# A change to a kernel

A Trainium2 kernel in Tile. Each change is traced through the code before it is run; then its result is given, and at the end why.

## The inputs

From the reference program:

~~~python
D_MODEL = 1024
BATCH = 1
SEQ = 256
DEPTH = 2
HEAD_DIM = 64
N_HEADS_A = 8
N_KV_A = 2
HPG_A = N_HEADS_A // N_KV_A
N_HEADS_B = 8
N_HEADS = N_HEADS_A + N_HEADS_B
WIDTH_A = N_HEADS_A * HEAD_DIM
WIDTH_B = N_HEADS_B * HEAD_DIM
MIX_WIDTH = WIDTH_A + WIDTH_B
KV_A = N_KV_A * HEAD_DIM
IN_SPLITS = (WIDTH_A, KV_A, KV_A, KV_A, KV_A, KV_A, KV_A, N_HEADS_A * 3, WIDTH_B, WIDTH_B, WIDTH_B)
IN_WIDTH = sum(IN_SPLITS)
CMP_LEN = 32
CMP_STRIDE = 16
CMP_HIDDEN = 256
SEL_BLOCK = 64
SEL_TOPK = 16
WIN_A = 512
NSA_QBLOCK = 64
DIL_PAIRS = ((128, 1), (512, 4), (2048, 16))
N_BUCKETS = 32
MAX_DISTANCE = 2048
D_FF = 2816
N_EXPERTS = 8
TOP_K = 2
D_FF_EXPERT = 3584
MOE_CHUNK = 256
RMS_EPS = 1e-6
NEG = -1e30
SCALE = HEAD_DIM ** -0.5
kernel_name = 'hymba_nsa_dilated_moe_trunk'
_drawn_inputs = setup_inputs
def setup_inputs(seed: int = 0) -> dict:
    key = jax.random.key(seed)
    k = jax.random.split(key, 24)
    n_dense = (DEPTH + 1) // 2
    n_moe = DEPTH // 2
    def nrm(kk, shape, scale):
        return jax.random.normal(kk, shape, jnp.float32) * scale
    def gain(kk, shape):
        return 1.0 + 0.02 * jax.random.normal(kk, shape, jnp.float32)
    return {
        'x': nrm(k[0], (BATCH, SEQ, D_MODEL), 1.0),
        'rel_bias': nrm(k[1], (N_BUCKETS, N_HEADS), 0.5),
        'attn_norm': gain(k[2], (DEPTH, D_MODEL)),
        'w_in': nrm(k[3], (DEPTH, D_MODEL, IN_WIDTH), D_MODEL ** -0.5),
        'nsa_q_norm': gain(k[4], (DEPTH, HEAD_DIM)),
        'nsa_k_norm': gain(k[5], (DEPTH, 3, HEAD_DIM)),
        'cmp_pos': nrm(k[6], (DEPTH, 2, CMP_LEN, HEAD_DIM), 0.1),
        'cmp_w1': nrm(k[7], (DEPTH, 2, CMP_LEN * HEAD_DIM, CMP_HIDDEN), (CMP_LEN * HEAD_DIM) ** -0.5),
        'cmp_b1': nrm(k[8], (DEPTH, 2, CMP_HIDDEN), 0.01),
        'cmp_w2': nrm(k[9], (DEPTH, 2, CMP_HIDDEN, HEAD_DIM), CMP_HIDDEN ** -0.5),
        'dil_q_norm': gain(k[10], (DEPTH, HEAD_DIM)),
        'dil_k_norm': gain(k[11], (DEPTH, HEAD_DIM)),
        'out_norm': gain(k[12], (DEPTH, MIX_WIDTH)),
        'w_out': nrm(k[13], (DEPTH, MIX_WIDTH, D_MODEL), MIX_WIDTH ** -0.5),
        'ffn_norm': gain(k[14], (DEPTH, D_MODEL)),
        'ffn_w_gate': nrm(k[15], (n_dense, D_MODEL, D_FF), D_MODEL ** -0.5),
        'ffn_w_up': nrm(k[16], (n_dense, D_MODEL, D_FF), D_MODEL ** -0.5),
        'ffn_w_down': nrm(k[17], (n_dense, D_FF, D_MODEL), D_FF ** -0.5),
        'router_w': nrm(k[18], (n_moe, D_MODEL, N_EXPERTS), D_MODEL ** -0.5),
        'exp_w_gate': nrm(k[19], (n_moe, N_EXPERTS, D_MODEL, D_FF_EXPERT), D_MODEL ** -0.5),
        'exp_w_up': nrm(k[20], (n_moe, N_EXPERTS, D_MODEL, D_FF_EXPERT), D_MODEL ** -0.5),
        'exp_w_down': nrm(k[21], (n_moe, N_EXPERTS, D_FF_EXPERT, D_MODEL), D_FF_EXPERT ** -0.5),
    }
def setup_inputs(seed=0):
    import zlib
    import numpy as np
    out = dict(_drawn_inputs(seed))
    spreads = {}
    factors = {'nsa_k_norm': 3.559, 'cmp_b1': 3.361, 'dil_q_norm': 2.712, 'dil_k_norm': 3.335}
    for name, (base, spread) in spreads.items():
        noise = np.random.default_rng([zlib.crc32(name.encode()), seed]).standard_normal(out[name].shape)
        drawn = base * np.exp(spread * noise) if base else spread * noise
        out[name] = jnp.asarray(drawn.astype(out[name].dtype))
    for name, factor in factors.items():
        out[name] = (out[name] * factor).astype(out[name].dtype)
    return out
~~~

## The kernel

This version passes the check below. Parts that the changes do not touch are left out, as marked.

~~~python
import math
from contextlib import ExitStack
import numpy as np
import concourse.bass as bass
import concourse.tile as tile
from concourse import mybir
from concourse._compat import with_exitstack
F32 = mybir.dt.float32
F32R = mybir.dt.float32r
BF16 = mybir.dt.bfloat16
I32 = mybir.dt.int32
U32 = mybir.dt.uint32
AF = mybir.ActivationFunctionType
ALU = mybir.AluOpType
AX = mybir.AxisListType
PSUM = bass.MemoryType.PSUM
DRAM = bass.MemoryType.DRAM
S = 256
NT = 2
D = 1024
KD = 8
# ... lines 22 to 25 left out
NE = 8
# ... lines 27 to 30 left out
W_A = 1304
GELU_C = math.sqrt(2.0 / math.pi)
C_ID, C_TRI, C_IOTA, C_BDM, C_VALID, C_END = 0, 128, 256, 386, 394, 396
R_AN, R_FN, R_ON, R_POS, R_B1, R_END = 0, 16, 32, 48, 112, 120
W1_AFTER = 0
MM, TR, ACC = 3, 2, 2
COMPRESS_FIRST = False
# ... lines 38 to 44 stand in the diff
        self.nc, self.specs, self.plain = nc, specs, plain
        self.raw_pool, self.part_pool = raw_pool, part_pool
        self.n_raw, self.n_part = n_raw, n_part
        self.raw = {}
        self.spare = {}
        self.ready = []
        self.loaded = self.used = 0
    def load(self, upto):
        while self.loaded < min(upto, len(self.specs)):
            src, nk, w = self.specs[self.loaded]
            if self.loaded in self.spare:
                t = self.raw_pool.tile([128, 2048], F32, name="raw", tag=self.spare[self.loaded])
            else:
                t = self.raw_pool.tile([128, 2048], F32, name="raw", tag="raw", bufs=self.n_raw)
# ... lines 59 to 61 left out
    def take_raw(self, i):
        self.load(i + 1)
        _, nk, w = self.specs[i]
        return self.raw.pop(i)[:, :nk * w].rearrange("p (k w) -> p k w", w=w)
    def next_raw(self):
        while self.used in self.plain:
            self.used += 1
        raw = self.take_raw(self.used)
        _, nk, w = self.specs[self.used]
# ... lines 71 to 75 left out
    def take(self):
        raw, nk, w = self.next_raw()
        out = []
        step = max(1, 1024 // w // 2 * 2)
        for k in range(0, nk, step):
            m = min(step, nk - k)
            src = raw[:, k:k + m, :].rearrange("p k w -> p (k w)")
            hi = self.part_pool.tile([128, 1024], F32R, name="whi", tag="whi", bufs=self.n_part)
            lo = self.part_pool.tile([128, 1024], F32R, name="wlo", tag="wlo", bufs=self.n_part)
            self.parts(src, hi[:, :m * w], lo[:, :m * w])
            out += [(hi[:, i * w:(i + 1) * w], lo[:, i * w:(i + 1) * w]) for i in range(m)]
        return out
class Flow:
# ... lines 89 to 93 left out
    def hi(self):
        ws = self.ws
        if ws.used < len(ws.specs):
            raw, nk, w = ws.next_raw()
            src = raw.rearrange("p k w -> p (k w)")
            hi = self.pool.tile([128, 2048], F32R, name="whi", tag="ehi", bufs=N_HI)
            ws.nc.scalar.activation(hi, src, AF.Copy)
            self.his.append((src, hi, nk, w))
# ... lines 102 to 109 left out
    def take(self):
        return self.full.pop(0)
@with_exitstack
def trunk_kernel(ctx: ExitStack, tc: tile.TileContext, T: dict, out: bass.AP):
    nc = tc.nc
    pe, act, dve, pool, sp = nc.tensor, nc.scalar, nc.vector, nc.gpsimd, nc.sync
    const = ctx.enter_context(tc.tile_pool(name="const", bufs=1))
    main = ctx.enter_context(tc.tile_pool(name="main", bufs=1))
    ps = ctx.enter_context(tc.tile_pool(name="ps", bufs=2, space=PSUM))
    dram = ctx.enter_context(tc.tile_pool(name="dram", bufs=1, space=DRAM))
    def bank(tag, bufs, name):
        return ps.tile([128, 512], F32, name=name, tag=tag, bufs=bufs)
    def mm_bank(name):
        return bank("mm", MM, name)
    def tr_bank(name):
        return bank("tr", TR, name)
    def cmp_bank(name):
        return bank("cmp", 1, name)
# ... lines 128 to 140 left out
    for l in range(L):
        w = T["w_in"][l]
        for c0, cw in A_CHUNKS:
            cols(w, 0, 4, c0, cw)
            cols(w, 4, 4, c0, cw)
        for i, (c0, cw) in enumerate(B_CHUNKS):
# ... lines 147 to 158 left out
        if l % 2 == 0:
# ... lines 160 to 163 left out
            for c0 in (0, 512):
                for k0 in range(0, KFF, 4):
                    cols(T["ffn_w_down"][l // 2], k0, min(4, KFF - k0), c0, 512)
        else:
            seq = [(e, c) for e in range(NE) for c in range(len(MOE_CHUNKS))]
            first = len(specs)
            for i in range(len(seq) + 1):
# ... lines 171 to 173 left out
                        cols(w, 0, 4, c * 512, 512)
                        cols(w, 4, 4, c * 512, 512)
                if i > 0:
                    pe_, pc = seq[i - 1]
                    for r0 in (0, 2):
# ... lines 179 to 185 stand in the diff
    sp.dma_start(out=vec0, in_=T["attn_norm"].rearrange("l (k p) -> (l k) p", p=128))
    cc = const.tile([128, C_END], F32, name="cc")
    sp.dma_start(out=cc, in_=T["c_pack"])
    for c in range(2):
        for t in range(NT):
            f = slice(c * 512, (c + 1) * 512)
            sp.dma_start(out=h[t][:, f], in_=T["x"][0, t * 128:(t + 1) * 128, f])
# ... lines 193 to 196 left out
    iota = cc[:, C_IOTA:C_IOTA + NE]
    slot = cc[:, C_IOTA + 1:C_IOTA + 129]
# ... lines 199 to 208 left out
    def column(row, n=1):
        first = R_FN if row >= R_FN else R_AN
        return vectors[first][:, row - first:row - first + n]
    def gain(row, l, k):
        return column(row + l * KD + k)
    def late_constants():
        vec1 = const.tile([R_END - R_FN, 128], F32, name="vec1")
        for row, end, v in ((R_FN, R_ON, T["ffn_norm"].rearrange("l (k p) -> (l k) p", p=128)),
                            (R_ON, R_POS, T["out_norm"].rearrange("l (k p) -> (l k) p", p=128)),
                            (R_POS, R_B1, T["cmp_pos"].rearrange("l v (q r) d -> (l v q) (r d)", r=2)),
                            (R_B1, R_END, T["cmp_b1"].rearrange("l v (u p) -> (l v u) p", p=128))):
# ... lines 220 to 235 left out
        hg = const.tile([128, 12], F32, name="hg")
# ... lines 237 to 242 left out
    before = const.tile([128, 128], BF16, name="before")
# ... lines 244 to 254 left out
        sp.dma_start(out=scr, in_=rv)
# ... lines 256 to 262 left out
        for _ in range(3):
# ... lines 264 to 277 left out
    def split_psum(hi, lo, src, scale=None):
        if scale is None:
            act.activation(hi, src, AF.Copy)
            dve.tensor_tensor(out=lo, in0=src, in1=hi.bitcast(F32), op=ALU.subtract)
        else:
            act.activation(hi, src, AF.Copy, scale=scale)
            dve.scalar_tensor_tensor(out=lo, in0=src, scalar=scale, in1=hi.bitcast(F32),
                                     op0=ALU.mult, op1=ALU.subtract)
# ... lines 286 to 298 left out
    def turn_h(c0, cw, ht):
        for k in range(c0 // 128, (c0 + cw) // 128, 2):
# ... lines 301 to 305 left out
            dst = ht[:, k:k + 2, :].rearrange("p k t -> p (k t)")
# ... lines 307 to 310 left out
    def residual(c0, cw, y, scale=None):
# ... lines 312 to 318 left out
        hi = main.tile([128, KD, S], F32R, name="uhi", tag="uhi")
        lo = main.tile([128, KD, S], F32R, name="ulo", tag="ulo")
# ... lines 321 to 328 left out
    def product3(dst, xh, xl, wh, wl, first, last):
        pe.matmul(dst, xh, wh, start=first, stop=False)
        pe.matmul(dst, xl, wh, start=False, stop=False)
        pe.matmul(dst, xh, wl, start=False, stop=last)
    def dense(dst, hi, lo, cw):
        for half in range(2):
# ... lines 335 to 338 left out
    def attention(l, apool, hi, lo, following):
# ... lines 340 to 350 left out
        sp.dma_start(out=tb, in_=bass.AP(tensor=a0.tensor, offset=8 * 512 + 128, ap=[[1, 128], [512, 8], [1, 256]]))
        def back_to_front(tbl, hd, x0, n, step=1):
            last = tbl.shape[-1] - 1 - x0
            return tbl[:, hd, last:(last - n * step if last >= n * step else None):-step]
        rs = row_rstd(h, D, "h")
        qv = main.tile([128, 2, NT, 512], F32, name="qv", tag="x7")
        qa, vb = qv[:, 0], qv[:, 1]
        pa = main.tile([128, NT, W_A - 512], F32, name="pa", tag="x6")
        pb = main.tile([128, NT, 1024], F32, name="pb", tag="x5")
        def project(c0, cw, off=0):
            dst = [mm_bank("pj") for _ in range(NT)]
# ... lines 362 to 366 left out
        def head_rstd(src, n, name, scale=None):
            ss = apool.tile([128, NT, n], F32, name="hss", tag="hss_" + name)
            for t in range(NT):
                sq = apool.tile([128, 512], F32, name="sq", tag="sq", bufs=SQ)
                for i, v in enumerate(src[t]):
                    w = v.shape[-1]
                    act.activation(sq[:, i * w:(i + 1) * w], v, AF.Square,
                                   scale=1.0 if scale is None else scale[:, t:t + 1])
                dve.tensor_reduce(out=ss[:, t, :], in_=sq[:, :n * HD].rearrange("p (n d) -> p n d", d=HD),
                                  axis=AX.X, op=ALU.add)
# ... lines 377 to 380 left out
        def norm_heads(dst, pj, c0, name, paired=False):
            r = head_rstd([[dst[t]] for t in range(NT)], 8, name, rs)
            for t in range(NT):
                o = pj[:, t, c0:c0 + 512]
                if paired:
                    dve.tensor_tensor(out=o.rearrange("p (i g d) -> p g i d", g=2, d=HD),
                                      in0=dst[t].rearrange("p (g i d) -> p g i d", g=2, d=HD),
                                      in1=r[:, t, :].rearrange("p (g i) -> p g i", g=2).unsqueeze(3)
                                      .to_broadcast([128, 2, 4, HD]), op=ALU.mult)
                else:
                    dve.tensor_tensor(out=o.rearrange("p (i d) -> p i d", d=HD),
                                      in0=dst[t].rearrange("p (i d) -> p i d", d=HD),
                                      in1=r[:, t, :].unsqueeze(2).to_broadcast([128, 8, HD]), op=ALU.mult)
        def norm_keys():
            k = [[pa[:, t, 256:384], pa[:, t, 512:640]] for t in range(NT)]
            r = head_rstd(k, 4, "ka")
            for t in range(NT):
                for i in range(2):
# ... lines 399 to 405 stand in the diff
                for j in range(m):
# ... lines 407 to 417 stand in the diff
            nj = t + 1
            def front(u, k):
                b = banks[k % len(banks)]("sc")
                ns = apool.tile([128, 512], F32, name="ns", tag="ns", bufs=2)
                mn = apool.tile([128, 4], F32, name="mn", tag="mn", bufs=3)
                scores(b, u)
                for i, (hd, _, _, den) in enumerate(u):
                    c = slice(i * J, (i + 1) * J)
                    dve.tensor_tensor_reduce(ns[:, c], b[:, c], back_to_front(tbl[hd // 4], hd % 4, x0, J), 1.0, 3.0e38,
                                             ALU.add, ALU.min, mn[:, i:i + 1])
                    act.activation(ns[:, c], ns[:, c], AF.Exp, bias=mn[:, i:i + 1], scale=-1.0,
# ... lines 429 to 445 left out
            for k, u in enumerate(units):
                _, ns = front(u, k)
# ... lines 448 to 450 left out
        def combine(o, den, t, br):
# ... lines 452 to 459 left out
            dst = oa[:, t, :]
            if br != 1:
                dst = main.tile([128, 512], F32, name="part", tag="junk")
# ... lines 463 to 473 left out
        def compress(kv):
# ... lines 475 to 477 left out
            for v in range(2):
                for g in range(2):
                    x = b[:, 2 * v + g, 0:120].rearrange("p (n q) -> p q n", q=8)
                    pos = column(R_POS + l * 32 + v * 16, 16)
# ... lines 482 to 501 left out
            x, y, th, ge = [gelu[:, i] for i in range(4)]
# ... lines 503 to 539 left out
        def compressed(t, qh, ql, kct, bd):
# ... lines 541 to 546 left out
            x0 = 31 + 128 * (1 - t)
            for g in range(2):
                c = slice(g * 4, g * 4 + 4)
                dve.tensor_tensor(out=cs[:, c, :], in0=b[:, :, g, 0:NCMP],
                                  in1=back_to_front(ta[g], slice(0, 4), x0, NCMP, 16), op=ALU.add)
            mn = apool.tile([128, 8], F32, name="cmn", tag="cmn")
            dve.tensor_reduce(out=mn, in_=cs, axis=AX.X, op=ALU.min)
            dve.tensor_tensor(out=cs, in0=cs, in1=mn.unsqueeze(2).to_broadcast([128, 8, NCMP]), op=ALU.subtract)
            act.activation(cp[t][:, :, 0:NCMP], cs, AF.Exp, scale=-1.0)
            den = apool.tile([128, 8], F32, name="cden", tag="cden")
            dve.tensor_reduce(out=den, in_=cp[t][:, :, 0:NCMP], axis=AX.X, op=ALU.add)
            b = tr_bank("cpT")
            pe.transpose(b[:, 0:128], cp[t].rearrange("p i n -> p (i n)"), ident)
            ct = apool.tile([128, 128], F32, name="ct", tag="ct")
            act.activation(ct, b[:, 0:128], AF.Copy)
            o = acc_bank("oc")
            pe.matmul(o, ct, bd.rearrange("p i d -> p (i d)"), start=True, stop=True)
# ... lines 564 to 576 stand in the diff
            act.activation(e3, pa[:, :, 768:792], AF.Exp, scale=-1.0)
            dve.tensor_scalar(out=e3, in0=e3, scalar1=1.0, scalar2=None, op0=ALU.add)
            dve.reciprocal(out=g3.rearrange("p t i b -> p t (i b)"), in_=e3)
            for t in range(NT):
                J = 128 * (t + 1)
                o = [acc_bank(f"o{br}") for br in range(2)]
                den = [apool.tile([128, 8], F32, name=f"den{br}", tag="den", bufs=4) for br in range(2)]
# ... lines 584 to 593 stand in the diff
                branch(units, t, scores, pa, ta, BANKS_A)
                for br in range(2):
                    combine(o[br], den[br], t, br + 1)
            if not COMPRESS_FIRST:
                bd, kct = compress(kv)
# ... lines 599 to 607 stand in the diff
                n = 4 // (t + 1)
                o = acc_bank("o")
                den = apool.tile([128, 8], F32, name="den", tag="den", bufs=4)
# ... lines 611 to 618 stand in the diff
                branch(units, t, scores, vb, (tb[:, 0:4], tb[:, 4:8]), BANKS_B)
                rd = apool.tile([128, 8], F32, name="rd", tag="rd", bufs=2)
                dve.reciprocal(out=rd, in_=den)
                dve.tensor_tensor(out=ob[:, t, :].rearrange("p (i d) -> p i d", d=HD),
                                  in0=o.rearrange("p (i d) -> p i d", d=HD),
                                  in1=rd.unsqueeze(2).to_broadcast([128, 8, HD]), op=ALU.mult)
        def w_out(oh, ol, scale, banks, after=None):
            for c in range(2):
                w = ws.take()
                for g0, cw in column_groups(c, after is not None):
                    y = out_banks(banks[c], cw)
                    g = slice(g0, g0 + cw)
# ... lines 631 to 653 left out
        nxt, after = following()
        w_out(pob[:, 0:4], pob[:, 4:8], rb, (mm_bank, acc_bank), after)
        return nxt
    def ffn(l, hi, lo):
        rs = row_rstd(h, D, "h")
# ... lines 659 to 670 left out
        for i, (c0, cw) in enumerate(FFN_CHUNKS):
            gh = main.tile([128, 2, NT, 512], F32, name="gh", tag=("x0", "x7")[i % 2])
            sg, hc = gh[:, 0], gh[:, 1]
# ... lines 674 to 679 left out
            for t in range(NT):
                dve.scalar_tensor_tensor(out=hc[:, t, :cw], in0=ub[t][:, :cw], scalar=rs[:, t:t + 1],
                                         in1=sg[:, t, :cw], op0=ALU.mult, op1=ALU.mult)
            turn(c0, cw, hc)
        hi, lo = parts()
        for c, bank in enumerate((mm_bank, acc_bank)):
            y = [bank("y") for _ in range(NT)]
            for k in range(KFF):
                if k % 4 == 0:
                    w = ws.take()
                for t in range(NT):
                    s = slice(t * 128, (t + 1) * 128)
                    product3(y[t], th[k // 8][:, k % 8, s], tl[k // 8][:, k % 8, s], *w[k % 4], k == 0, k == KFF - 1)
            residual(c * 512, 512, y)
            lift(R_AN, l + 1, c * 512, 512, hi, lo)
        return hi, lo
    def moe(l, mpool, lb, hg, scale_rest):
        mx = mpool.tile([128, NT, 8], F32, name="mx")
        ix = mpool.tile([128, NT, 8], U32, name="ix")
        fx = mpool.tile([128, NT, 8], F32, name="fx")
        one = [mpool.tile([128, NT, NE], F32, name=f"one{i}") for i in range(2)]
        sel = mpool.tile([128, NT, NE], BF16, name="sel")
# ... lines 702 to 713 stand in the diff
            return v.unsqueeze(2).to_broadcast([128, NT, NE])
        ss = main.tile([128, NT], F32, name="ss", tag="ss_h", bufs=2)
        rs = main.tile([128, NT], F32, name="y_h", tag="rs_y_h", bufs=2)
        def squares():
            for t in range(NT):
                junk = main.tile([128, D], BF16, name="junk", tag="junk")
                act.activation(junk, h[t], AF.Square, accum_out=ss[:, t:t + 1])
        def rstd_steps():
            ms = main.tile([128, NT], F32, name="ms_h", tag="rs_m_h", bufs=2)
            w = main.tile([128, NT], F32, name="w_h", tag="rs_w_h")
            ish = main.tile([128, NT], I32, name="i_h", tag="rs_i_h")
            yield dve.tensor_scalar(out=ms, in0=ss, scalar1=1.0 / D, scalar2=EPS, op0=ALU.mult, op1=ALU.add)
            yield dve.tensor_single_scalar(out=ish, in_=ms.bitcast(I32), scalar=1, op=ALU.logical_shift_right)
            yield dve.tensor_scalar(out=rs.bitcast(I32), in0=ish, scalar1=-1.0, scalar2=float(0x5f3759df),
                                    op0=ALU.mult, op1=ALU.add)
            for _ in range(3):
# ... lines 730 to 752 stand in the diff
            dve.tensor_tensor(out=x[:, :, 1, :], in0=b.rearrange("p (k t) -> p k t", k=4),
                              in1=x[:, :, 0, :].bitcast(F32), op=ALU.subtract)
        def rstd_of(e):
            so = held[e][0]
            b = tr_bank("rl")
            for t in range(NT):
# ... lines 759 to 765 stand in the diff
            b = tr_bank("pl")
            for t in range(NT):
                pe.transpose(b[:, t * 128:(t + 1) * 128], so[:, t, :], ident)
            for t in range(NT):
                pe.matmul(b[:, 256:257], so[:, t, :], gte[:, t, e:e + 1], start=(t == 0), stop=(t == NT - 1))
            st = mpool.tile([128, S], F32R, name="st", tag="st", bufs=3)
            act.activation(st, b[:, 0:256], AF.Copy)
            gs = mpool.tile([128, 1], F32, name="gs", tag="gs", bufs=2)
            dve.tensor_copy(gs, b[:, 256:257])
            return st, gs
        def by_number(e, many, fewer):
            with tc.If(held[e][3] > 64) as cond:
                many()
# ... lines 779 to 801 stand in the diff
            b = tr_bank("eT")
# ... lines 803 to 812 stand in the diff
                f = slice(n * 512, (n + 1) * 512)
                if lower:
                    dve.scalar_tensor_tensor(out=yhl[:, 1, f], in0=y[n], scalar=gs, in1=yhl[:, 0, f].bitcast(F32),
                                             op0=ALU.mult, op1=ALU.subtract)
                else:
                    act.activation(yhl[:, 0, f], y[n], AF.Copy, scale=gs)
        def scatter(c, t, first, pair):
            f = slice(c * 512, (c + 1) * 512)
            b = tr_bank("scat")
            for i, (st, yhl) in enumerate(pair):
                for j in range(2):
                    pe.matmul(b, st[:, t * 128:(t + 1) * 128], yhl[:, j, f], start=(i + j == 0), stop=(i + 1 == len(pair) and j == 1))
            return t, f, first, b
        def gain_of(t, f, first, b):
            dve.tensor_tensor(out=acc[t][:, f], in0=(h if first else acc)[t][:, f], in1=b, op=ALU.add)
        last = len(MOE_CHUNKS) - 1
        seq = [(e, c) for e in range(NE) for c in range(len(MOE_CHUNKS))]
        left, pair = [], []
        flow = Flow(ws, mpool, DEEP)
        def router():
            rstd = rstd_steps()
            squares()
            for t in range(NT):
                dve.max(out=mx[:, t, :], in_=lb[t])
# ... lines 837 to 842 stand in the diff
            dve.tensor_tensor(out=sel, in0=one[0], in1=one[1], op=ALU.add)
            next(rstd)
            next(rstd)
            rb = tr_bank("rk")
            pe.matmul(rb[:, 0:NE], before, sel[:, 0, :], start=True, stop=True)
            pe.matmul(rb[:, NE:2 * NE], ones, sel[:, 0, :], start=True, stop=False)
            pe.matmul(rb[:, NE:2 * NE], before, sel[:, 1, :], start=False, stop=True)
            cb = tr_bank("count")
            for t in range(NT):
                pe.matmul(cb[:, 0:NE], ones, sel[:, t, :], start=(t == 0), stop=(t == NT - 1))
            dve.scalar_tensor_tensor(out=pos, in0=rb[:, 0:2 * NE].rearrange("p (t e) -> p t e", t=NT), scalar=1.0,
# ... lines 854 to 875 stand in the diff
                                  op=ALU.add)
            rstd_of(0)
            dve.tensor_tensor(out=gt[:, 1, :], in0=mx[:, :, 1], in1=mx[:, :, 0], op=ALU.subtract)
            dve.tensor_tensor(out=gt[:, 1, :], in0=gt[:, 1, :], in1=rs, op=ALU.mult)
            flow.lo()
            act.activation(gt[:, 1, :], gt[:, 1, :], AF.Exp)
            flow.hi()
        def gates():
            dve.tensor_scalar(out=gt[:, 0, :], in0=gt[:, 1, :], scalar1=1.0, scalar2=None, op0=ALU.add)
            dve.reciprocal(out=gt[:, 0, :], in_=gt[:, 0, :])
            dve.tensor_tensor(out=gt[:, 1, :], in0=gt[:, 1, :], in1=gt[:, 0, :], op=ALU.mult)
            for i in range(2):
                dve.tensor_tensor(out=one[i], in0=one[i], in1=per_expert(gt[:, i, :]), op=ALU.mult)
            dve.tensor_tensor(out=gte, in0=one[0], in1=one[1], op=ALU.add)
# ... lines 890 to 918 stand in the diff
                if prev:
                    pe_, pc, ht = prev
                    if pc == 0:
                        y = [acc_bank("ey") for _ in range(2)]
                    down(pe_, pc, ht, y, 0)
                    flow.hi()
                    flow.lo()
                    final = step == seq[-1]
                    if final:
# ... lines 928 to 936 stand in the diff
                    elif step:
                        ht, b = turn(e, sg)
                        upper(ht, b)
                    flow.hi()
# ... lines 941 to 949 stand in the diff
                        weigh(gs, y, yhl, False)
                        weigh(gs, y, yhl, True)
                        pair[-1] = st, yhl
                        if pe_ % 2 or pe_ == NE - 2:
                            left.extend((n, t, pe_ == 1, pair) for n in range(2) for t in range(NT))
                            pair = []
                elif step:
                    ht, b = turn(e, sg)
                    upper(ht, b)
                    lower(ht, b)
                if step:
                    prev = e, c, ht
                    if (e, c) == (0, 0):
                        gates()
                    if (e, c) == (0, 2):
# ... lines 965 to 975 stand in the diff
            for n in range(2):
                for t in range(NT):
                    f = slice(n * 512, (n + 1) * 512)
# ... lines 979 to 987 stand in the diff
        keep = dram.tile([128, 2 * NT, NE], F32, name="keep")
        sp.dma_start(out=keep, in_=pg.rearrange("p a t e -> p (a t) e"))
        def piece(src, nk, w):
            t = main.tile([128, 2048], F32, name="raw", tag="raw", bufs=N_RAW).rearrange("p (k w) -> p k w", w=w)
            sp.dma_start(out=t, in_=src.rearrange("e (k p) f -> p (e k) f", p=128))
            return t
        with tc.For_i(0, NE, 1) as e:
# ... lines 995 to 1001 stand in the diff
            for i in range(2):
                for t in range(NT):
                    pe.matmul(b[:, i:i + 1], so[:, t, :], c[:, NT + t, :] if i == 0 else rs[:, t:t + 1],
                              start=(t == 0), stop=(t == NT - 1))
            gs = mpool.tile([128, 2], F32, name="bgs", tag="rl", bufs=2)
            dve.tensor_copy(gs, b[:, 0:2])
            x = main.tile([128, KD, 128], F32, name="bx", tag="uhi")
# ... lines 1009 to 1017 stand in the diff
                gu = []
                for w in ("exp_w_gate", "exp_w_up"):
                    b = mm_bank("bgu")
                    for half in range(2):
                        wt = piece(T[w][l // 2, es, half * 512:(half + 1) * 512, f], 4, 512)
                        for kk in range(4):
                            k = half * 4 + kk
                            pe.matmul(b, x[:, k, :], wt[:, kk, :], start=(k == 0), stop=(k == KD - 1))
                    gu.append(b)
                sg = mpool.tile([128, 512], F32, name="bsg", tag="esg")
                act.activation(sg, gu[0], AF.Silu, scale=gs[:, 1:2])
                hc = sg
                dve.scalar_tensor_tensor(out=hc, in0=gu[1], scalar=gs[:, 1:2], in1=sg, op0=ALU.mult, op1=ALU.mult)
# ... lines 1031 to 1033 left out
                ht = mpool.tile([128, 512], F32, name="bht", tag="eth")
# ... lines 1035 to 1048 left out
            for m in range(2):
                f = slice(m * 512, (m + 1) * 512)
                ys = mpool.tile([128, 512], F32, name="bys", tag="esg")
                act.activation(ys, y[m], AF.Copy, scale=gs[:, 0:1])
                for t in range(NT):
                    b = tr_bank("bs")
                    pe.matmul(b, st[:, t * 128:(t + 1) * 128], ys, start=True, stop=True)
                    dve.tensor_tensor(out=acc[t][:, f], in0=acc[t][:, f], in1=b, op=ALU.add)
    hi, lo = parts()
    for c in range(2):
        lift(R_AN, 0, c * 512, 512, hi, lo)
    hg, qg, relb, w2, wr = late_constants()
    for l in range(L):
        def to_ffn():
            hi, lo = parts()
            return (hi, lo), lambda c0, cw: lift(R_FN, l, c0, cw, hi, lo)
        def to_moe():
            ht = main.tile([128, KD, S], F32, name="ht", tag="uhi")
# ... lines 1067 to 1080 stand in the diff
                    for t in range(NT):
# ... lines 1082 to 1088 stand in the diff
            nxt = attention(l, apool, hi, lo, to_moe if l % 2 else to_ffn)
        if l % 2 == 0:
            hi, lo = ffn(l, *nxt)
        else:
            parts_scope.close()
            with tc.tile_pool(name=f"moe{l}", bufs=1) as mpool:
                moe(l, mpool, *nxt)
def _constants():
# ... lines 1097 to 1105 left out
    scaled = np.log(np.maximum(dist, 1).astype(np.float32) / np.float32(16)) / np.float32(math.log(2048 / 16))
# ... lines 1107 to 1141 left out
~~~

## The check

Each version is built for the chip and then run in the instruction-level simulator with its race detector on. The run must end, and the outputs must be finite and agree with the reference within bounds. A version can fail by a data race, a semaphore race, a deadlock, NaN or inf, wrong values, a read of memory that it has not written, or a refusal by the build. The simulator fills memory that was never written with NaN and refuses most reads of bytes that still belong to an earlier tile. Tile gives a tile its slot at its first write; tiles of one tag take their slots in the order in which the code first writes them, while other ready work may be reordered; a deadlock over slots is found when the kernel is built.

## Change 1, to the kernel above

~~~diff
--- before.py
+++ after.py
@@ -38,7 +38,7 @@
 SQ = 2
 PER = 1
 N_RAW, N_PART = 4, 5
-DEEP = N_RAW + 5
+DEEP = N_RAW + 4
 N_HI, N_LO = 4, 3
 class Weights:
     def __init__(self, nc, specs, plain, raw_pool, part_pool, n_raw, n_part):
@@ -179,7 +179,7 @@
                         rows(T["exp_w_down"][l // 2, pe_], pc * 4 + r0, 2)
     parts_scope = ExitStack()
     ws = Weights(nc, specs, plain, main, parts_scope.enter_context(tc.tile_pool(name="parts", bufs=1)), N_RAW, N_PART)
-    later = ("x6", "x5", "x3", "x7", "x4")
+    later = ("x6", "x5", "x3", "x7")
     ws.spare = {i: later[(i - first) % DEEP - N_RAW] for i in range(first, len(specs)) if (i - first) % DEEP >= N_RAW}
     h = [main.tile([128, D], F32, name=f"h{t}") for t in range(NT)]
     vec0 = const.tile([R_FN, 128], F32, name="vec0")
@@ -399,7 +399,7 @@
                     v = k[t][i].rearrange("p (n d) -> p n d", d=HD)
                     dve.tensor_tensor(out=v, in0=v, in1=r[:, t, 2 * i:2 * i + 2].unsqueeze(2)
                                       .to_broadcast([128, 2, HD]), op=ALU.mult)
-        def heads_t(dst, pj, c0, n, scale):
+        def heads_t(dst, pj, c0, n, scale, apart=False):
             for i in range(0, n, 2):
                 m = min(2, n - i)
                 b = tr_bank("ht")
@@ -407,11 +407,14 @@
                     for t in range(NT):
                         c = c0 + (i + j) * 128
                         pe.transpose(b[:, j * S + t * 128:j * S + (t + 1) * 128], pj[:, t, c:c + 128], ident)
-                if isinstance(dst, tuple):
-                    hi, lo = [d[:, i:i + m, :].rearrange("p i t -> p (i t)") for d in dst]
-                    split_psum(hi, lo, b[:, :m * S], scale)
-                else:
-                    act.activation(dst[:, i:i + m, :].rearrange("p i t -> p (i t)"), b[:, :m * S], AF.Copy, scale=scale)
+                for p, r in ((slice(0, 64), 0), (slice(64, 128), 1)) if apart else ((slice(0, 128), None),):
+                    def part(d):
+                        d = d if r is None else d[:, r]
+                        return d[p, i:i + m, :].rearrange("p i t -> p (i t)")
+                    if isinstance(dst, tuple):
+                        split_psum(part(dst[0]), part(dst[1]), b[p, :m * S], scale[p])
+                    else:
+                        act.activation(part(dst), b[p, :m * S], AF.Copy, scale=scale[p])
         def branch(units, t, scores, vpj, tbl, banks):
             J = 128 * (t + 1)
             x0 = 128 * (1 - t)
@@ -564,13 +567,14 @@
             combine(o, den, t, 0)
         def group_a(dq):
             q = main.tile([128, 2, 4, S], F32R, name="qta", tag="x2")
-            k = apool.tile([128, 2, 2, S], F32R, name="kta")
+            k = apool.tile([128, 2, 2, 2, S], F32R, name="kta")
+            pool.memset(k.bitcast(F32), 0.0)
             qh, ql, kh, kl = q[:, 0], q[:, 1], k[:, 0], k[:, 1]
             norm_heads(dq, qa, 0, "qa", paired=True)
             norm_keys()
             heads_t((qh, ql), qa, 0, 4, qg[:, l:l + 1])
-            heads_t((kh[:, 0:1], kl[:, 0:1]), pa, 256, 1, hg[:, 3 + l * 3:4 + l * 3])
-            heads_t((kh[:, 1:2], kl[:, 1:2]), pa, 512, 1, hg[:, 4 + l * 3:5 + l * 3])
+            heads_t((kh[:, :, 0:1], kl[:, :, 0:1]), pa, 256, 1, hg[:, 3 + l * 3:4 + l * 3], True)
+            heads_t((kh[:, :, 1:2], kl[:, :, 1:2]), pa, 512, 1, hg[:, 4 + l * 3:5 + l * 3], True)
             if COMPRESS_FIRST:
                 bd, kct = compress(kv)
             e3 = apool.tile([128, NT, 24], F32, name="e3")
@@ -584,10 +588,9 @@
                 def scores(b, u):
                     for i in range(0, len(u), 2):
                         g, qi = divmod(u[i][0], 4)
-                        p = slice(g * 64, g * 64 + 64)
                         c = slice(t * 128, (t + 1) * 128)
-                        product3(b[:, i * J:(i + 2) * J].rearrange("p (b j) -> p b j", b=2), qh[p, qi, c], ql[p, qi, c],
-                                 kh[p, :, 0:J], kl[p, :, 0:J], True, True)
+                        product3(b[:, i * J:(i + 2) * J].rearrange("p (b j) -> p b j", b=2), qh[:, qi, c], ql[:, qi, c],
+                                 kh[:, g, :, 0:J], kl[:, g, :, 0:J], True, True)
                 n = 2 // (t + 1)
                 units = [[(g * 4 + u * n + i, (384, 640)[br] + g * HD, o[br], den[br])
                           for i in range(n) for br in range(2)] for u in range(4 // n) for g in range(2)]
@@ -599,9 +602,10 @@
             for t in range(NT):
                 compressed(t, qh, ql, kct, bd)
         def group_b(ob):
-            qkt = main.tile([128, 8, S], F32, name="qktb", tag="x4")
-            qt, kt = qkt[:, 0:4], qkt[:, 4:8]
-            heads_t(kt, pb, 512, 4, hg[:, 10 + l:11 + l])
+            qt = main.tile([128, 4, S], F32, name="qtb", tag="x4")
+            kt = main.tile([128, 2, 4, S], F32, name="ktb", tag="x2")
+            pool.memset(kt, 0.0)
+            heads_t(kt, pb, 512, 4, hg[:, 10 + l:11 + l], True)
             heads_t(qt, pb, 0, 4, qg[:, 8 + l:9 + l])
             for t in range(NT):
                 J = 128 * (t + 1)
@@ -611,8 +615,7 @@
                 def scores(b, u):
                     for i, (hd, _, _, _) in enumerate(u):
                         qi, r = divmod(hd, 2)
-                        p = slice(r * 64, r * 64 + 64)
-                        pe.matmul(b[:, i * J:(i + 1) * J], qt[p, qi, t * 128:(t + 1) * 128], kt[p, qi, 0:J],
+                        pe.matmul(b[:, i * J:(i + 1) * J], qt[:, qi, t * 128:(t + 1) * 128], kt[:, r, qi, 0:J],
                                   start=True, stop=True)
                 units = [[(2 * (u * n + i) + r, (2 * (u * n + i) + r) * HD, o, den) for i in range(n)]
                          for u in range(4 // n) for r in range(2)]
@@ -702,12 +705,13 @@
         pos = mpool.tile([128, NT, NE], F32, name="pos")
         few = mpool.tile([128, NE], F32, name="few")
         number = mpool.tile([128, NE], I32, name="number")
+        small = mpool.tile([128, NE], I32, name="small")
         most = mpool.tile([128, 1], F32, name="most")
         flag = mpool.tile([128, 1], I32, name="flag")
         both = mpool.tile([128, 128], F32, name="both")
         gt = mpool.tile([128, 2, NT], F32, name="gt")
         gte = mpool.tile([128, NT, NE], F32, name="gte")
-        acc = [mpool.tile([128, D], F32, name=f"acc{t}") for t in range(NT)]
+        acc = h
         again = tri
         ie = iota.unsqueeze(1).to_broadcast([128, NT, NE])
         def per_expert(v):
@@ -730,23 +734,28 @@
                 yield dve.tensor_tensor(out=w, in0=rs, in1=rs, op=ALU.mult)
                 yield dve.scalar_tensor_tensor(out=w, in0=w, scalar=-0.5, in1=ms, op0=ALU.mult, op1=ALU.mult)
                 yield dve.scalar_tensor_tensor(out=rs, in0=w, scalar=1.5, in1=rs, op0=ALU.add, op1=ALU.mult)
-        def slots(e):
-            so = mpool.tile([128, NT, 128], F32, name="so", tag="so", bufs=2)
-            own = so[:, 0, :]
-            dve.scalar_tensor_tensor(out=own, in0=again, scalar=few[:, e:e + 1], in1=slot, op0=ALU.mult, op1=ALU.add)
-            for t in reversed(range(NT)):
-                dve.tensor_scalar(out=so[:, t, :], in0=own, scalar1=pos[:, t, e:e + 1], scalar2=None,
-                                  op0=ALU.is_equal)
-            x = main.tile([128, KD, 2, 128], F32R, name="xe", tag=("ulo", "uhi")[e % 2])
-            held[e] = [so, x]
-        def gather(e, k):
-            so, x = held[e][:2]
-            b = tr_bank("ga")
-            for j in range(4):
-                f = slice((k + j) * 128, (k + j + 1) * 128)
+        def slots(es):
+            n = len(es)
+            so = mpool.tile([128, NT, 2, 128], F32R, name="so", tag="so")
+            for i, e in enumerate(es):
+                own = so[:, 0, i, :]
+                dve.scalar_tensor_tensor(out=own, in0=again, scalar=few[:, e:e + 1], in1=slot, op0=ALU.mult, op1=ALU.add)
+                for t in reversed(range(NT)):
+                    dve.tensor_scalar(out=so[:, t, i, :], in0=own.bitcast(F32), scalar1=pos[:, t, e:e + 1], scalar2=None,
+                                      op0=ALU.is_equal)
+                x = main.tile([128, KD, 2, 128], F32R, name="xe", tag=("ulo", "uhi", "x4")[e % 3])
+                held[e] = [so[:, :, i, :].bitcast(F32), x]
+            return so[:, :, 0:n, :], [held[e][1] for e in es]
+        def gather(pair_, k):
+            so, xs = pair_
+            n = len(xs)
+            b = tr_bank("ga").rearrange("p (i e t) -> p i e t", i=2, e=2)
+            f = slice(k * 128, (k + 1) * 128)
+            for i in range(2):
                 for t in range(NT):
-                    pe.matmul(b[:, j * 128:(j + 1) * 128], hg[:, t, f], so[:, t, :], start=(t == 0), stop=(t == NT - 1))
-            return x[:, k:k + 4], b
+                    pe.matmul(b[:, i, 0:n, :], hg[i][:, t, f], so[:, t], start=(t == 0), stop=(t == NT - 1))
+            for i, x in enumerate(xs):
+                act.activation(x[:, k], b[:, :, i, :], AF.Copy)
         def upper(x, b):
             act.activation(x[:, :, 0, :], b.rearrange("p (k t) -> p k t", k=4), AF.Copy)
         def lower(x, b):
@@ -759,7 +768,8 @@
                 pe.matmul(b[:, 0:1], so[:, t, :], rs[:, t:t + 1], start=(t == 0), stop=(t == NT - 1))
             rl = mpool.tile([128, 1], F32, name="rl", tag="rl", bufs=2)
             dve.tensor_copy(rl, b[:, 0:1])
-            held[e] += rl, pe.value_load(number[0:1, e:e + 1], min_val=0, max_val=S)
+            held[e] += (rl, pe.value_load(number[0:1, e:e + 1], min_val=0, max_val=S),
+                        pe.value_load(small[0:1, e:e + 1], min_val=0, max_val=1))
         held = {}
         def place(e):
             so = held[e][0]
@@ -779,23 +789,24 @@
             with cond.Else():
                 fewer()
         HI, LO, MIX = slice(0, 128), slice(128, 256), slice(64, 192)
-        def terms(e, x, mix, steps):
+        def terms(e, x, steps, part=None):
             x = x.rearrange("p k i t -> p k (i t)")
             def many():
                 for b, k, wh, wl, first, last in steps:
                     product3(b, x[:, k, HI], x[:, k, LO], wh, wl, first, last)
-            def few():
+            def fewer():
                 for b, k, wh, wl, first, last in steps:
+                    b = b if part is None else part
                     pe.matmul(b, x[:, k, MIX], wh, start=first, stop=False)
                     pe.matmul(b, x[:, k, MIX], wl, start=False, stop=last)
-            if mix:
-                by_number(e, many, few)
-            else:
-                many()
-        def up(e, x, b, half, mix):
-            terms(e, x, mix, [(b, k, wh, wl, k == 0, k == KD - 1) for k, (wh, wl) in enumerate(flow.take(), half * 4)])
+            by_number(e, many, fewer)
+        def up(e, x, b, half, part=None):
+            terms(e, x, [(b, k, wh, wl, k == 0, k == KD - 1) for k, (wh, wl) in enumerate(flow.take(), half * 4)], part)
+        def whole(e, b, part):
+            with tc.If(held[e][4] > 0):
+                pe.matmul(b, both, part, start=True, stop=True)
         def down(e, c, ht, y, half):
-            terms(e, ht, True, [(y[n], half * 2 + i, wh[:, n * 512:(n + 1) * 512], wl[:, n * 512:(n + 1) * 512],
+            terms(e, ht, [(y[n], half * 2 + i, wh[:, n * 512:(n + 1) * 512], wl[:, n * 512:(n + 1) * 512],
                                  c + half + i == 0, c == len(MOE_CHUNKS) - 1 and half + i == 2)
                                 for i, (wh, wl) in enumerate(flow.take()) for n in range(2)])
         def turn(e, hc):
@@ -803,10 +814,10 @@
             def many():
                 for f in range(4):
                     pe.transpose(b[:, f * 128:(f + 1) * 128], hc[:, f * 128:(f + 1) * 128], ident)
-            def few():
+            def fewer():
                 for f in range(4):
                     pe.matmul(b[:, f * 128:(f + 1) * 128], hc[:, f * 128:(f + 1) * 128], both, start=True, stop=True)
-            by_number(e, many, few)
+            by_number(e, many, fewer)
             return mpool.tile([128, 4, 2, 128], F32R, name="eth", tag="eth"), b
         def weigh(gs, y, yhl, lower):
             for n in range(2):
@@ -837,6 +848,7 @@
             for t in range(NT):
                 dve.max_index(out=ix[:, t, :], in_max=mx[:, t, :], in_values=lb[t])
             flow.hi()
+            flow.hi()
             dve.tensor_copy(fx, ix)
             for i in range(2):
                 dve.tensor_tensor(out=one[i], in0=ie, in1=per_expert(fx[:, :, i]), op=ALU.is_equal)
@@ -854,22 +866,20 @@
                                      in1=sel, op0=ALU.add, op1=ALU.mult)
             dve.tensor_scalar(out=few, in0=cb[:, 0:NE], scalar1=64.0, scalar2=None, op0=ALU.is_le)
             next(rstd)
-            slots(0)
-            x0 = gather(0, 0)
-            flow.hi()
-            upper(*x0)
+            dve.tensor_copy(number, cb[:, 0:NE])
+            dve.tensor_copy(small, few)
+            dve.tensor_reduce(out=most, in_=cb[:, 0:NE], axis=AX.X, op=ALU.max)
+            first_ = slots([0])
+            for k in range(4):
+                gather(first_, k)
             scale_rest()
-            x1 = gather(0, 4)
-            upper(*x1)
+            for k in range(4, KD):
+                gather(first_, k)
             flow.hi()
             flow.lo()
-            lower(*x0)
             for _ in rstd:
                 pass
-            lower(*x1)
-            dve.tensor_copy(number, cb[:, 0:NE])
             flow.lo()
-            dve.tensor_reduce(out=most, in_=cb[:, 0:NE], axis=AX.X, op=ALU.max)
             dve.tensor_scalar(out=flag, in0=most, scalar1=-128.0, scalar2=0.0, op0=ALU.add, op1=ALU.max)
             for i in range(2):
                 dve.tensor_tensor(out=both[:, i * 64:(i + 1) * 64], in0=ident[:, 0:64], in1=ident[:, 64:128],
@@ -890,29 +900,34 @@
         with tc.manual_schedule():
             pool.memset(again[:, 0:64], 0.0)
             pool.memset(again[:, 64:128], -64.0)
+            gp = cmp_bank("gp")
+            dve.memset(gp, 0.0)
             prev = None
             router()
             for step in seq + [None]:
                 e, c = step or (NE, 0)
                 if step:
-                    _, x, rl, _ = held[e]
-                    b = mm_bank("eg")
-                    up(e, x, b, 0, False)
+                    _, x, rl, _, _ = held[e]
+                    g = mm_bank("eg")
+                    up(e, x, g, 0, gp)
                     flow.hi()
                     flow.lo()
-                    up(e, x, b, 1, False)
-                    sg = mpool.tile([128, 512], F32, name="esg", tag="esg")
-                    act.activation(sg, b, AF.Silu, scale=rl)
+                    up(e, x, g, 1, gp)
+                    ge = mpool.tile([128, 512], F32, name="ege", tag="ege")
+                    act.activation(ge, gp, AF.Copy)
                     add = scatter(*left.pop(0)) if left else None
                     flow.hi()
                     flow.lo()
                     if add:
                         gain_of(*add)
                     b = mm_bank("eu")
-                    up(e, x, b, 0, True)
+                    up(e, x, b, 0)
+                    whole(e, g, ge)
+                    sg = mpool.tile([128, 512], F32, name="esg", tag="esg")
+                    act.activation(sg, g, AF.Silu, scale=rl)
                     flow.hi()
                     flow.lo()
-                    up(e, x, b, 1, True)
+                    up(e, x, b, 1)
                     dve.scalar_tensor_tensor(out=sg, in0=b, scalar=rl, in1=sg, op0=ALU.mult, op1=ALU.mult)
                     flow.hi()
                     flow.lo()
@@ -928,9 +943,9 @@
                         nxt, b = turn(e, sg)
                         upper(nxt, b)
                         lower(nxt, b)
-                    g = None
-                    if step and e + 1 < NE and c in (3, 4):
-                        g = gather(e + 1, (c - 3) * 4)
+                    if step and e % 2 == 0 and c >= 3:
+                        for k in range((c - 3) * 2, (c - 2) * 2):
+                            gather(coming, k)
                     down(pe_, pc, ht, y, 1)
                     if final:
                         ht = nxt
@@ -941,9 +956,6 @@
                     flow.lo()
                     if step and not final:
                         lower(ht, b)
-                    if g:
-                        upper(*g)
-                        lower(*g)
                     if pc == last:
                         st, gs = pair[-1]
                         yhl = main.tile([128, 2, D], F32R, name="yhl", tag=f"x{1 + pe_ % 2}")
@@ -965,11 +977,10 @@
                         over = nc.values_load(flag[0:1, 0:1], min_val=0, max_val=128)
                     if c == 1:
                         pair.append(place(e))
-                    if e + 1 < NE:
-                        if c == 2:
-                            slots(e + 1)
-                        if c == 5:
-                            rstd_of(e + 1)
+                    if c == 2 and e % 2 == 0:
+                        coming = slots([i for i in (e + 1, e + 2) if i < NE])
+                    if c == 5 and e + 1 < NE:
+                        rstd_of(e + 1)
             while left:
                 gain_of(*scatter(*left.pop(0)))
         def store():
@@ -979,9 +990,9 @@
                     sp.dma_start(out=out[0, t * 128:(t + 1) * 128, f], in_=acc[t][:, f])
         store()
         with tc.If(over > 0):
-            beyond(l, mpool, acc, pos, gte, rs)
+            beyond(l, mpool, acc, hg, pos, gte, rs)
             store()
-    def beyond(l, mpool, acc, pos, gte, rs):
+    def beyond(l, mpool, acc, hg, pos, gte, rs):
         pg = mpool.tile([128, 2, NT, NE], F32, name="pg")
         dve.tensor_scalar(out=pg[:, 0], in0=pos, scalar1=-128.0, scalar2=None, op0=ALU.add)
         dve.tensor_copy(pg[:, 1], gte)
@@ -995,7 +1006,7 @@
             es = bass.ds(e, 1)
             c = mpool.tile([128, 2 * NT, 1], F32, name="bc", tag="bc")
             sp.dma_start(out=c, in_=keep[:, :, es])
-            so = mpool.tile([128, NT, 128], F32, name="bso", tag="so", bufs=2)
+            so = mpool.tile([128, NT, 128], F32, name="bso", tag="so")
             for t in range(NT):
                 dve.tensor_scalar(out=so[:, t, :], in0=slot, scalar1=c[:, t, :], scalar2=None, op0=ALU.is_equal)
             b = tr_bank("bq")
@@ -1009,9 +1020,11 @@
             for k in range(KD):
                 b = tr_bank("bg")
                 f = slice(k * 128, (k + 1) * 128)
-                for t in range(NT):
-                    pe.matmul(b[:, 0:128], h[t][:, f], so[:, t, :], start=(t == 0), stop=(t == NT - 1))
-                act.activation(x[:, k, :], b[:, 0:128], AF.Copy, scale=gain(R_FN, l, k))
+                for i in range(2):
+                    for t in range(NT):
+                        pe.matmul(b[:, 0:128], hg[i][:, t, f].bitcast(F32), so[:, t, :], start=(i + t == 0),
+                                  stop=(i + t == NT))
+                act.activation(x[:, k, :], b[:, 0:128], AF.Copy)
             y = [acc_bank("by") for _ in range(2)]
             for n in range(len(MOE_CHUNKS)):
                 f = slice(n * 512, (n + 1) * 512)
@@ -1067,14 +1080,20 @@
             row = main.tile([128, D], F32, name="row", tag="x1")
             v = T["ffn_norm"][l]
             sp.dma_start(out=row, in_=bass.AP(tensor=v.tensor, offset=v.offset, ap=[[0, 128], [1, D]]))
-            rows_g = main.tile([128, NT, D], F32, name="hg_rows", tag="x0")
+            hh = main.tile([128, NT, D], F32R, name="hgh", tag="x0")
+            hl = main.tile([128, NT, D], F32R, name="hgl", tag="x2")
             wg = const.tile([128, KD, NE], F32, name="wg")
             dve.tensor_tensor(out=wg, in0=wr, in1=column(R_FN + l * KD, KD).unsqueeze(2).to_broadcast([128, KD, NE]),
                               op=ALU.mult)
             lb = [bank("lg")[:, 0:NE] for bank in (cmp_bank, mm_bank)]
-            def scale_rows(f):
-                for t in range(NT):
-                    dve.tensor_tensor(out=rows_g[:, t, f], in0=h[t][:, f], in1=row[:, f], op=ALU.mult)
+            def scale_rows(f, ts=range(NT)):
+                for t in ts:
+                    dve.tensor_tensor(out=hl[:, t, f].bitcast(F32), in0=h[t][:, f], in1=row[:, f], op=ALU.mult)
+                for t in ts:
+                    act.activation(hh[:, t, f], hl[:, t, f].bitcast(F32), AF.Copy)
+                for t in ts:
+                    dve.tensor_tensor(out=hl[:, t, f], in0=hl[:, t, f].bitcast(F32), in1=hh[:, t, f].bitcast(F32),
+                                      op=ALU.subtract)
             def after(c0, cw):
                 turn_h(c0, cw, ht)
                 for k in range(c0 // 128, (c0 + cw) // 128):
@@ -1082,7 +1101,7 @@
                         pe.matmul(lb[t], ht[:, k, t * 128:(t + 1) * 128], wg[:, k, :], start=(k == 0), stop=(k == KD - 1))
                 if c0 + cw <= 512:
                     scale_rows(slice(c0, c0 + cw))
-            return (lb, rows_g, lambda: scale_rows(slice(512, D))), after
+            return (lb, (hh, hl), lambda: scale_rows(slice(512, D))), after
         with tc.tile_pool(name=f"attn{l}", bufs=1) as apool:
             if l == 0:
                 bias_rows(apool)
~~~

### Trace

1. Inventory, in the diff's order.
- `DEEP` goes from 9 to 8 and `later` loses "x4".
- `heads_t` gains `apart`, which writes partitions 0:64 and 64:128 to separate, zero-padded planes.
- `kta` grows by a dimension and gets a Pool memset. Group A scores contract over 128 partitions.
- Group B has `qt` in x4 and `kt` in x2, with a memset.
- MoE adds `small`, and `acc = h`.
- `slots`/`gather` handle two experts at a time. `so` is F32R with one buffer, and `xe` rotates over ulo, uhi, x4.
- `rstd_of` adds a second `value_load`. `terms`/`up`/`whole` put the few-token gate product in `gp`.
- The router is reordered. A `gp` bank (tag cmp) is taken and cleared before `router()`.
- The main loop uses `ge`, `whole`, `coming`. `beyond` reads `hg`.
- `to_moe` splits the scaled rows into `hh` (x0) and `hl` (x2).

2. Prefetch slots. With `DEEP` = 8 the expression `(i - first) % DEEP - N_RAW` runs 0..3 for residues 4..7, which are the four names in `later`. Residues 0..3 use "raw" with four buffers. Index 4 is never asked for, so the shorter tuple fits.

3. `heads_t` with `apart`. For `kh[:, :, 0:1]` the shape is [128,2,1,256]. `d[:, r]` gives [128,1,256], and `d[p, 0:1, :]` a half of it, 256 columns, against `b[p, :256]`. For `kt` [128,2,4,256], `d[:, r]` gives [128,4,256] and m = 2 gives 512 columns. The inputs of `scalar_tensor_tensor` start at 0 or all at 64, the same quadrant. `scale[p]` would fail on a None, but every printed call passes a column.

4. Zero planes. Is a bank half or an SBUF half left unwritten? `pool.memset(k.bitcast(F32), 0.0)` and `pool.memset(kt, 0.0)` cover the whole tiles, both in SBUF, which GpSimd may write. The product `qh[:, qi, c]` against `kh[:, g, :, 0:J]` then adds zero from the other half's partitions. Values hold. Whether the builder objects to an F32R operand zeroed through an F32 view is not shown; the Trainium skill does not say.

5. Group B slots. `ktb` is 2*4*256*4 = 8192 bytes, equal to `qta` (2*4*256*4). Both are in x2, so one simply waits for the other's readers; the two uses are in separate functions with no interleaving visible.

6. `gather`. `b` viewed as p,2,2,128 holds hi and lo halves of two experts. For i = 0, t = 0..1 accumulates into columns 0:n*128, and for i = 1 into 256:256+n*128. The second `start` clears the bank's written bits, but group i = 0 is already complete, so no sum is lost. The copies `act.activation(x[:, k], b[:, :, i, :], AF.Copy)` move [128,2,128]. The selection is 0/1, so gathered hi and lo parts stay as split.

7. `so` with one buffer. At e = 0, c = 1, `place(0)` reads it, and c = 2 calls `slots([1, 2])`. Experts 1 and 2 are placed at e = 1 and e = 2 with c = 1, before `slots([3, 4])` at e = 2, c = 2. `rstd_of(2)` runs at e = 1, c = 5. At the end `slots([7])` has n = 1. The `xe` tags go 0→ulo, 1→uhi, 2→x4, 3→ulo, 4→uhi, 5→x4, 6→ulo, 7→uhi, each taken after its earlier expert's last `up`. Closed by the order of those lines.

8. The new bank. `lb = [bank("lg")[:, 0:NE] for bank in (cmp_bank, mm_bank)]` puts `lb[0]` in tag cmp, and `cmp_bank` has one buffer. In `moe`, inside `tc.manual_schedule()`, `gp = cmp_bank("gp")` and `dve.memset(gp, 0.0)` stand before `router()`. Who still reads `lb[0]`? `router` does: `dve.max(out=mx[:, t, :], in_=lb[t])` and `dve.max_index(... in_values=lb[t])`, both on the Vector engine, both after the memset. The memset is `gp`'s first write, so it needs the slot, which is free only after those reads. If the block keeps the written order, as its name suggests, the memset stands in front of the reads it waits for on one FIFO engine, a cycle. If the scheduler may move the reads ahead, it dissolves; so this one depends on how `manual_schedule` behaves.

9. The split rows. `hl = main.tile([128, NT, D], F32R, name="hgl", tag="x2")` sits in `main`, opened with `bufs=1`. Its readers are `gather`, through `hg[i][:, t, f]`, at e = 0, 2, 4, 6 with c ≥ 3, and `beyond`, through `hg[i][:, t, f].bitcast(F32)`. Who else takes x2 in the MoE? The unchanged `yhl = main.tile([128, 2, D], F32R, name="yhl", tag=f"x{1 + pe_ % 2}")`. For pe_ = 0 this is x1, held by `row`, whose last reading is in `scale_rest` inside the router. For pe_ = 1 it is x2.

10. Running that by hand. Expert 1's last chunk is finished while step is (2, 0); there `weigh(gs, y, yhl, False)` first writes the pe_ = 1 `yhl` and needs slot x2. Slot x2 belongs to `hl`, whose release follows all its accessors. Still to come: `gather(coming, k)` at (2, 3) onward for experts 3 and 4, then 5 and 6, then 7, then `beyond`. Could reordering rescue it? Gathers for later experts might in principle move ahead, but `beyond` cannot: it stands under `tc.If(over > 0)`, after `store()`, an If being scheduled as a unit, and it updates `acc`. The `acc` it updates is fed by `gain_of(*scatter(...))`, whose pair holds that very `yhl`. So `yhl` waits on `beyond`, and `beyond` waits on `yhl`'s consumers. Being in an If does not remove its accesses at build. The cycle is closed on every order.

11. Previously the rows were only in x0 (`tag="x0"`), which no `yhl` takes; the collision comes with the second tile.

12. Remaining places. `acc = h`: `gain_of` reads h and writes h in place, at the same indices, while gathers read the `hg` copies, so nothing else needs the old h; `squares` ran in the router. `gp` accumulates only in the few branch, and the memset keeps it finite otherwise. `whole` is a product of `both` and `ge` in F32 into `g`, overwriting only when `small` is 1.

13. Weighing. The x2 cycle between `hl` and the odd experts' `yhl` is certain on any schedule; the cmp cycle likely comes even earlier in the same block. Both are waits over slots, found when the kernel is built. The forecast is a deadlock.

Verdict before the run: it deadlocks (chance of passing: 4 in 100).

### Result

The version deadlocked.

~~~text
DeadlockException: Deadlock detected!
Tile raw_4892 (needed by I-4893, InstDMACopy from kernel.py::59) is waiting for a slot of tag 'raw' (without tag= or offset=, a tile's tag is its name) of pool 'main' (bufs=4); all of that tag's slots are held by raw_4773, raw_4775, raw_4777, raw_4779.
Tile gp_4793 (needed by I-4794, InstMemset from kernel.py::904) is waiting for a slot of tag 'cmp' of pool 'ps' (bufs=1); all of that tag's slots are held by lg_4601.
If the tiles on a line above must be live at the same time, raise bufs= for their tag or give some of them another tag.
  line 1156, in kernel: with _tile.TileContext(nc) as tc:
~~~

## Trying a fix

Step 8's cycle is the one reported: gp_4793, I-4794, the memset at line 904, waits for lg_4601 in tag cmp; raw_4892 is likely stalled behind it. The repair must also supply a slot for step 10's unreported x2 clash, with no more SBUF.

~~~diff
--- before.py
+++ after.py
@@ -901,8 +901,8 @@
             pool.memset(again[:, 0:64], 0.0)
             pool.memset(again[:, 64:128], -64.0)
+            prev = None
+            router()
             gp = cmp_bank("gp")
             dve.memset(gp, 0.0)
-            prev = None
-            router()
             for step in seq + [None]:
                 e, c = step or (NE, 0)
@@ -944,6 +944,6 @@
                         upper(nxt, b)
                         lower(nxt, b)
-                    if step and e % 2 == 0 and c >= 3:
-                        for k in range((c - 3) * 2, (c - 2) * 2):
+                    if step and e % 2 == 0 and c >= 4:
+                        for k in range((c - 4) * 3, min((c - 3) * 3, KD)):
                             gather(coming, k)
                     down(pe_, pc, ht, y, 1)
@@ -959,5 +959,6 @@
                     if pc == last:
                         st, gs = pair[-1]
-                        yhl = main.tile([128, 2, D], F32R, name="yhl", tag=f"x{1 + pe_ % 2}")
+                        yhl = main.tile([128, 2, D], F32R, name="yhl",
+                                        tag=("ulo", "uhi", "x4")[(pe_ + 2) % 3] if pe_ % 2 else "x1")
                         weigh(gs, y, yhl, False)
                         weigh(gs, y, yhl, True)
~~~

The memset now follows both readers of lg. Odd yhl tiles borrow ulo, x4, uhi, ulo, each idle then; their four scatters end at c = 4, before the gathers, now three, three and two at c = 4 to 6, refill that slot. All are 8192 bytes, so space is unchanged. x2 stays with hl through beyond. Left-out flow lines, registers for the second value_load and untested numerics remain risks, so passing is likely but not sure. Chance of passing: 73 in 100.

The patched version was refused by the build.

~~~text
DOES NOT COMPILE: [INTERNAL_ERROR] [NCC_INLA001] Unhandled exception with message: === BIR verification failed ===
Reason: Instruction output is consumed by FP32r matmult I-4835 but is not rounded to FP32r
Instruction: I-4661
Opcode: TensorTensor
Instruction Source: (TensorTensor: I-4661)Source Kernel "kernel:"File "kernel.py",line 1092
Output index: 0
Argument AP:
Access Pattern: [[2048,128],[1,512]]
Offset: 0
Memory Location: {hgl_4598}@SB<0,132192>(128x8192)#Internal DebugInfo: <hgl_4598||[128, 2, 1024]>
[cut]
~~~

### A second try, on top of the first

The slot cycle is gone: building reached the verifier, which now shows a fault that the deadlock hid. I-4661, a TensorTensor at line 1092, writes 512 columns of hgl_4598 and is not rounded to FP32r, although FP32r matmult I-4835 consumes that tile. It is the product in scale_rows, written through hl[:, t, f].bitcast(F32) and only later overwritten by the rounded difference; the message is cut. The change set this off by using hl as scratch. The unrounded product needs a tile that no FP32r matmul reads. Tag junk already holds 2048 bytes per partition, exactly 512 F32 columns, and split_psum supplies both rounded writes. The other printed F32 write into an F32R tile, the kta memset, is not reported; its matmuls come earlier, so it is likely accepted.

~~~diff
--- before.py
+++ after.py
@@ -1090,10 +1090,7 @@
             def scale_rows(f, ts=range(NT)):
                 for t in ts:
-                    dve.tensor_tensor(out=hl[:, t, f].bitcast(F32), in0=h[t][:, f], in1=row[:, f], op=ALU.mult)
-                for t in ts:
-                    act.activation(hh[:, t, f], hl[:, t, f].bitcast(F32), AF.Copy)
-                for t in ts:
-                    dve.tensor_tensor(out=hl[:, t, f], in0=hl[:, t, f].bitcast(F32), in1=hh[:, t, f].bitcast(F32),
-                                      op=ALU.subtract)
+                    scaled = main.tile([128, 512], F32, name="scaled", tag="junk")[:, :f.stop - f.start]
+                    dve.tensor_tensor(out=scaled, in0=h[t][:, f], in1=row[:, f], op=ALU.mult)
+                    split_psum(hh[:, t, f], hl[:, t, f], scaled)
             def after(c0, cw):
                 turn_h(c0, cw, ht)
~~~

Both tiles that the gathers read now get only F32R writes. Each scaled tile is written, copied and subtracted before the next takes junk, so the single slot closes no cycle, also in the router's written order, where squares is finished with it. No space is added. The kta memset may still be refused, and the numerics and registers have not yet been run, but the verifier naming only hgl speaks for passing. Chance of passing: 75 in 100.

The patched version passed the check.

The run confirms that the build accepts both patches and the simulator's outputs agree; it does not prove the `yhl` and gather hunks alone, and the patched version was not run on a chip. It cures the slot waits. In the refused version the rounded difference overwrote the product before any gather read those columns of `hl`, so the second patch meets the verifier's demand and leaves the values that the gathers read as they were. Given up are the memset ahead of the router and gathers starting at c = 3. "their four scatters end at c = 4" fails for expert 7: `while left` runs its scatters after the loop, where no gather refills `ulo`. No further place shows.

## Why change 1 failed

The rule that decides is the build's: a tile gets its slot at its first write and, when all of its tag's slots are held, only after all accesses of a holder. That `tc.manual_schedule()` keeps the written order is inferred from its name and the runs. Before the change, cmp had no new tenant ahead of `router()`.

The second rule is the verifier's: it refused a TensorTensor that writes, without rounding to FP32r, a tile that an FP32r matmul consumes. It does not refuse every write through an F32 view, since it accepts the zero memset of `kta`. The old `rows_g` was F32.

On a chip. The build stops while the instructions are being ordered, so no program exists and nothing reaches a chip.

The trace in hindsight. The forecast was right. Step 13 calls only the x2 cycle certain, while the message names the cmp one, which step 13 rightly expected to come earlier. Step 8 found the real pair and left it conditional on `manual_schedule`; the result settles that the memset was not moved behind the reads.

Step 5's sizes hold: `qta` and `ktb` are each 2*4*256*4 = 8192 bytes per partition. Step 9's list of the readers of `hl` leaves out `gather(first_, k)` in `router()` and the reads in `scale_rows`, which changes nothing in its argument. Step 12's "while gathers read the `hg` copies, so nothing else needs the old h" holds.

Steps 9 and 10 describe the x2 conflict between `hl` and the odd `yhl`. No message shows it, and the patched version does not have it, so no run tested it alone.

The trace missed the fault behind the deadlock, the unrounded product in `scale_rows`. Step 4 asked the right question, of F32 writes into an F32R operand, but only of the `kta` memset; the patched version keeps that memset and passes, so the build accepts it.

To carry over. When a new tile takes a tag whose slots are all held, find the present holders and check that for one of them no remaining use waits for the new tile's first write, for example through data or, in a manually ordered block, through the written order.
